# Two-layer modulated transformer with attention, gated recurrences and MLP

A Trainium2 kernel in Tile, and a series of changes to it. Each change is traced through the code, then its result is given.

The program is unrolled in Python for two layers: `start` loads the conditioning rows and six token tiles, `first` builds the modulated input `hT`, and generators then issue the projections, recurrences, attention and MLP. Each weight piece of [128, 1024] is loaded into a `wr` tile and split into a high and a low float32r part, and matmuls sum three products of such parts in PSUM. ScalarE, VectorE and GpSimd evacuate, normalise and gate, while queued generators in `side` are advanced in order by `step`. Working tiles share a few slots per tag (13 for `u`, 4 for `v`, 3 for `t`, 4 for `wr`), and PSUM is split into three `d`, two double-width `S` and one `q` tile. Tile derives the semaphores from the tile accesses, and a tile takes a slot only when every access to the slot's earlier holder has finished.

## The inputs

The reference program's inputs, by name, type and shape:

~~~text
x: float32 [1, 512, 1024]
c: float32 [1, 1024]
ctx: float32 [1, 256, 1024]
c_ctx: float32 [1024]
w_mod: float32 [2, 1024, 6144]
b_mod: float32 [2, 6144]
norm_gains: float32 [2, 4, 1024]
w_in: float32 [2, 1024, 10528]
a_sink: float32 [2, 8]
b_rel_bias: float32 [2, 8, 15, 31]
c_lower_bounds: float32 [2, 512]
c_norm: float32 [2, 128]
d_gate_up: float32 [2, 2, 16, 256]
d_gate_bias: float32 [2, 2, 256]
d_norm: float32 [2, 128]
w_branch: float32 [2, 4, 512, 1024]
w_out: float32 [2, 1024, 1024]
w_ff1: float32 [2, 1024, 4096]
w_ff2: float32 [2, 4096, 1024]
~~~

## The kernel

This version passes the check below. Parts that the changes do not touch are left out, as marked.

~~~python
from contextlib import ExitStack
import numpy as np
import concourse.bass as bass
import concourse.tile as tile
from concourse import mybir
F32 = mybir.dt.float32
F32R = mybir.dt.float32r
BF16 = mybir.dt.bfloat16
U8 = mybir.dt.uint8
AF = mybir.ActivationFunctionType
ALU = mybir.AluOpType
AX = mybir.AxisListType
D = 1024
NLAT = 512
NTOK = 768
DEPTH = 2
FF = 4096
EPS = 1e-6
NEG = -1e30
_SIZES = dict(a_q=512, a_k=128, a_v=128, b_q=512, b_k=512, b_v=512, c_q=512, c_ff=512, c_fb=512, c_i=512,
              c_g=512, d_q=256, d_k=256, d_v=512, gk_f=16, gk_b=16, d_g=512, merge=4096)
_OFF = {}
_o = 0
for _n, _s in _SIZES.items():
    _OFF[_n] = _o
    _o += _s
HALVES = ((0, 384), (384, 384))
LAT = ((0, 512),)
def run_all(gen):
    for _ in gen:
        pass
class Weights:
    NR, NH = 2, 4
    def __init__(self, b, wp, n):
        self.b, self.wp, self.n = b, wp, n
        self.specs = []
        self.pos = self.nsplit = self.ndma = self.freed = 0
        self.raw, self.parts = {}, {}
        self.pool_share = 0.0
        self.credit = 0.0
        self.extra = 0
        self.hold = False
    def dma(self):
        i = self.ndma
        t = self.b.w.tile([128, 1024], F32, tag="wr", name=f"wr{i}")
        self.b.nc.sync.dma_start(t, self.wp[i])
        self.raw[i] = t
        self.ndma += 1
    def split(self):
        i = self.nsplit
        nc = self.b.nc
        while self.ndma <= i:
            self.dma()
        raw = self.raw.pop(i)
        if self.extra < 0:
            hi, lo = self.b.v("wh", F32R), self.b.v("wl", F32R)
        else:
            hi = self.b.w.tile([128, 1024], F32R, tag="wh", name=f"wh{i}")
            lo = self.b.w.tile([128, 1024], F32R, tag="wl", name=f"wl{i}")
        nc.scalar.activation(hi, raw, AF.Copy)
        self.credit += self.pool_share
        if self.credit >= 1.0:
            self.credit -= 1.0
            nc.gpsimd.tensor_tensor(lo, raw, hi.bitcast(F32), op=ALU.subtract)
        else:
            nc.vector.tensor_tensor(lo, raw, hi.bitcast(F32), op=ALU.subtract)
        self.parts[i] = (hi, lo)
        self.nsplit += 1
        while not self.hold and self.ndma < min(self.n, self.nsplit + self.NR):
            self.dma()
    def fill(self):
        while not self.hold and self.nsplit < self.n and self.nsplit - self.freed < self.NH:
            self.split()
    def more(self):
        if self.nsplit < self.n:
            self.extra = -1
            self.split()
            self.extra = 0
    def next(self, spec):
        i = self.pos
        self.specs.append(spec)
        self.pos += 1
        if self.nsplit <= i:
            self.split()
        self.fill()
        return self.parts.pop(i)
    def done(self, n=1):
        self.freed += n
class Builder:
    def __init__(self, tc, a, np_pieces):
        self.tc, self.nc, self.a = tc, tc.nc, a
        self.np_pieces = np_pieces
        self.uid = 0
        self.side = []
        self.bank = 0
    def nm(self, s):
        self.uid += 1
        return f"{s}_{self.uid}"
    def u(self, name, dt=F32):
        return self.p.tile([128, 1536], dt, tag="u", name=self.nm(name))
    def v(self, name, dt=F32):
        return self.p.tile([128, 1024], dt, tag="v", name=self.nm(name))
    def small(self, shape, name, dt=F32):
        return self.sm.tile(shape, dt, tag="sm", name=self.nm(name))
    def t5(self, name):
        return self.p.tile([128, 512], F32, tag="t", name=self.nm(name))
    def psd(self, name="pd"):
        return self.pd.tile([128, 512], F32, tag="d", name=self.nm(name))
    def pss(self, name="ps"):
        return self.psS.tile([128, 1024], F32, tag="S", name=self.nm(name))
    def psq(self, name="pq"):
        return self.pq.tile([128, 512], F32, tag="q", name=self.nm(name))
    def step(self, n=1):
        for _ in range(n):
            while self.side:
                try:
                    next(self.side[0])
                    break
                except StopIteration:
                    self.side.pop(0)
    def drain(self, left=0):
        while len(self.side) > left:
            run_all(self.side.pop(0))
    def finish(self, gen):
        while gen in self.side:
            run_all(self.side.pop(0))
    def load(self, name, shape, src, after=None):
        t = self.cp.tile(shape, F32, name=name)
        if after is not None:
            self.nc.gpsimd.tensor_copy(t[(slice(None),) + (slice(0, 1),) * (len(shape) - 1)].rearrange(
                "p a b -> p (a b)") if len(shape) == 3 else t[:, 0:1], after)
        self.nc.gpsimd.dma_start(t, src)
        return t
    def consts_first(self):
        nc, a, cp = self.nc, self.a, self.cp
        self.ident = self.load("ident", [128, 128], a["ident"])
        self.ngT = self.load("ngT", [128, 4, 8], a["ngT"])
        self.bmod = self.load("bmod", [128, 2, 6, 8], a["bmod"])
        self.gbias = self.load("gbias", [128, 2, 4], a["gbias"])
        self.mhalf = cp.tile([128, 8], F32, name="mhalf")
        nc.gpsimd.memset(self.mhalf, -0.5)
        self.ones = cp.tile([128, 128], F32, name="ones")
        nc.gpsimd.memset(self.ones, 1.0)
        self.n1 = cp.tile([128, 4, 8], F32, name="n1")
        for l in range(2):
            for i, g in enumerate((1, 4)):
                nc.vector.scalar_tensor_tensor(self.n1[:, 2 * l + i], self.bmod[:, l, g], 1.0, self.ngT[:, 2 * l + i],
                                               op0=ALU.add, op1=ALU.mult)
    def consts(self):
        nc, a, cp, load = self.nc, self.a, self.cp, self.load
        after = self.mods[:, 1, 7, 0:1]
        self.gain = load("gain", [128, 4], a["gain"], after)
        lm = self.v("lmask")
        nc.gpsimd.tensor_copy(lm[:, 0:1], after)
        nc.gpsimd.dma_start(lm.rearrange("p (b t) -> p b t", b=8), a["lmask"])
        self.lmask = cp.tile([128, 8, 128], U8, name="lmask8")
        nc.vector.tensor_copy(self.lmask, lm.rearrange("p (b t) -> p b t", b=8))
        self.clb = load("clb", [128, 2, 4], a["clb"], after)
        self.rope = load("rope", [128, 2, 512], a["rope"], after)
        self.sink = load("sink", [128, 2, 8], a["sink"].partition_broadcast(128), after)
        am = self.t5("amask")
        nc.gpsimd.tensor_copy(am[:, 0:1], after)
        nc.gpsimd.dma_start(am[:, :256], a["amask"])
        self.amask = cp.tile([128, 256], BF16, name="amaskb")
        self.identb = cp.tile([128, 128], BF16, name="identb")
        nc.vector.tensor_copy(self.amask, am[:, :256])
        nc.vector.tensor_copy(self.identb, self.ident)
        lb = cp.tile([128, 6, 4], F32, name="lb")
        c0, c1 = self.clb[:, 0, :], self.clb[:, 1, :]
        nc.vector.tensor_tensor(lb[:, 0], c0, c1, op=ALU.max)
        nc.vector.tensor_tensor(lb[:, 1], c0, lb[:, 0], op=ALU.subtract)
        nc.vector.tensor_tensor(lb[:, 2], c1, lb[:, 0], op=ALU.subtract)
        nc.scalar.activation(lb[:, 1:3], lb[:, 1:3], AF.Exp)
        nc.vector.tensor_tensor(lb[:, 0], lb[:, 1], lb[:, 2], op=ALU.add)
        nc.vector.reciprocal(lb[:, 0], lb[:, 0])
        nc.vector.tensor_tensor(lb[:, 1], lb[:, 1], lb[:, 0], op=ALU.mult)
        nc.vector.tensor_tensor(lb[:, 2], lb[:, 2], lb[:, 0], op=ALU.mult)
        nc.vector.tensor_tensor(lb[:, 3], lb[:, 1], lb[:, 2], op=ALU.add)
        nc.vector.tensor_tensor(lb[:, 4], lb[:, 3], lb[:, 1], op=ALU.subtract)
        nc.vector.tensor_scalar(lb[:, 5], lb[:, 4], -1.0, 1.0, op0=ALU.mult, op1=ALU.add)
        self.lb, self.omlb = lb[:, 4], lb[:, 5]
    def mod_dot(self, t, cb, dst, junk):
        nc = self.nc
        for w, c in enumerate(cb):
            nc.vector.scalar_tensor_tensor(junk, t, 1.0, c, op0=ALU.mult, op1=ALU.mult, accum_out=dst[:, w:w + 1])
    def mod_end(self, l, g, nw, mods, k=slice(None)):
        nc = self.nc
        d = mods[:, g, k, :nw]
        n = d.shape[1]
        if g in (1, 4):
            i = 2 * l + (g == 4)
            ng, n1 = (t[:, i, k, None].to_broadcast([128, n, nw]) for t in (self.ngT, self.n1))
            nc.vector.tensor_tensor(d, d, ng, op=ALU.mult)
            nc.vector.tensor_tensor(d, d, n1, op=ALU.add)
        else:
            nc.vector.tensor_tensor(d, d, self.bmod[:, l, g, k, None].to_broadcast([128, n, nw]), op=ALU.add)
    def wmT(self, l, g, k):
        t = self.w.tile([128, 1024], F32, tag="wr", name=self.nm("wm"))
        self.nc.sync.dma_start(t, self.a["wmT"][l * 4 + (0, 1, None, 2, 3)[g], k])
        return t
    def mod_feature(self, groups, mods):
        nc = self.nc
        cb = [self.v("cb") for _ in range(max(n for _, _, n in groups))]
        for w, c in enumerate(cb):
            nc.sync.dma_start(c, self.cdram[w].partition_broadcast(128))
        junk = self.v("mj")
        jobs = [(l, g, nw, k) for l, g, nw in groups for k in range(8)]
        ts = [self.wmT(*jobs[0][:2], 0)]
        yield
        for i, (l, g, nw, k) in enumerate(jobs):
            if i + 1 < len(jobs):
                ts.append(self.wmT(*jobs[i + 1][:2], jobs[i + 1][3]))
            self.mod_dot(ts.pop(0), cb[:nw], mods[:, g, k], junk)
            if k == 7:
                self.mod_end(l, g, nw, mods)
            yield
    def mod_gate(self, l, g, nw, out):
        nc = self.nc
        acc = [self.v("macc") for _ in range(nw)]
        ng = self.u("ngb")[:, :1024]
        nc.sync.dma_start(ng, self.a["norm_gains"][l, 1 if g == 2 else 3].partition_broadcast(128))
        for w in range(nw):
            nc.gpsimd.memset(acc[w], 0.0)
            nc.sync.dma_start(acc[w][0:1, :], self.a["b_mod"][l:l + 1, g * 1024:(g + 1) * 1024])
        def piece(k):
            t = self.w.tile([128, 1024], F32, tag="wr", name=self.nm("wm"))
            nc.sync.dma_start(t, self.a["wmg"][l, g // 3, k])
            return t
        ts = [piece(0)]
        yield
        for k in range(8):
            if k < 7:
                ts.append(piece(k + 1))
            t = ts.pop(0)
            for w in range(nw):
                nc.vector.scalar_tensor_tensor(acc[w], t, self.sc[:, k, w:w + 1], acc[w], op0=ALU.mult, op1=ALU.add)
            yield
        for _ in range(4):
            yield
        for w in range(nw):
            ps = self.pss("gv")
            for h in range(2):
                nc.tensor.matmul(ps[:, h * 512:(h + 1) * 512], self.ones, acc[w][:, h * 512:(h + 1) * 512],
                                 start=True, stop=True)
            t = self.v("gvec")
            nc.vector.tensor_tensor(t, ps, ng, op=ALU.mult)
            out.append(t)
        yield
    def start(self):
        nc, cp, a = self.nc, self.cp, self.a
        cb = [self.v("cb") for _ in range(2)]
        for w in range(2):
            nc.sync.dma_start(cb[w], a["crow"][w].partition_broadcast(128))
        cvec = cp.tile([128, 8, 2], F32, name="cvec")
        nc.scalar.dma_start(cvec, a["cvec"])
        self.consts_first()
        sg = self.v("csig")
        for w in range(2):
            nc.scalar.activation(sg, cb[w], AF.Sigmoid)
            nc.vector.tensor_tensor(cb[w], cb[w], sg, op=ALU.mult)
        self.sc = cp.tile([128, 8, 2], F32, name="csilu")
        nc.scalar.activation(self.sc, cvec, AF.Sigmoid)
        nc.vector.tensor_tensor(self.sc, self.sc, cvec, op=ALU.mult)
        junk = self.v("mj")
        wm = [self.wmT(0, g, k) for k in range(2) for g in range(2)]
        src = self.x_src(0, 0)
        xs = []
        for t in range(6):
            xt = self.u("xt")[:, :1024]
            nc.scalar.dma_start(xt, src[t])
            xs.append(xt)
        ss = self.small([128, 8], "ss")
        hT = self.hT = self.new_hT()
        def mod(k):
            for g in range(2):
                self.mod_dot(wm.pop(0), cb, self.mods[:, g, k], junk)
                self.mod_end(0, g, 2, self.mods, slice(k, k + 1))
        def norm():
            for t, xt in enumerate(xs):
                jk = self.t5("sq")
                for h in range(2):
                    nc.scalar.activation(jk, xt[:, h * 512:(h + 1) * 512], AF.Square, accum_out=ss2[:, 2 * t + h:2 * t + h + 1])
                nc.gpsimd.tensor_tensor(ss[:, t:t + 1], ss2[:, 2 * t:2 * t + 1], ss2[:, 2 * t + 1:2 * t + 2], op=ALU.add)
                r = self.rstd(ss[:, t:t + 1], 1, 1.0 / D, nc.gpsimd)
                nc.scalar.activation(xt, xt, AF.Identity, scale=r)
        ss2 = self.small([128, 12], "ss2")
        def first(k):
            if k == 0:
                mod(0)
                norm()
            elif k < 7:
                wm.extend(self.wmT(0, g, k + 1) for g in range(2))
            if k < 7:
                mod(k + 1)
            px = self.pss("xT")
            for t, xt in enumerate(xs):
                nc.tensor.transpose(px[:, t * 128:(t + 1) * 128], xt[:, k * 128:(k + 1) * 128], self.ident)
            h = self.v("h0")[:, :NTOK]
            for w, (t0, t1) in enumerate(((0, NLAT), (NLAT, NTOK))):
                nc.scalar.activation(h[:, t0:t1], px[:, t0:t1], AF.Identity, scale=self.mods[:, 1, k, w:w + 1],
                                     bias=self.mods[:, 0, k, w:w + 1])
            nc.scalar.activation(hT[0][:, k], h, AF.Copy)
            nc.gpsimd.tensor_tensor(hT[1][:, k], h, hT[0][:, k].bitcast(F32), op=ALU.subtract)
            if k == 7:
                for w in range(2):
                    nc.sync.dma_start(self.cdram[w:w + 1], cb[w][0:1, :])
                self.consts()
        self.first = first
    def rstd(self, ss, n, scale, eng=None):
        nc = self.nc
        r = self.small([128, 8], "rstd")
        (eng or nc.vector).tensor_scalar(r[:, :n], ss, scale, EPS, op0=ALU.mult, op1=ALU.add)
        nc.gpsimd.tensor_tensor(r[:, :n], r[:, :n], self.mhalf[:, :n], op=ALU.pow)
        return r[:, :n]
    def norm_h(self, x, t, hT, sc, sh, urgent):
        nc = self.nc
        ss = self.small([128, 8], "ss")
# ... lines 318 to 338 left out
    def new_hT(self):
        return (self.hp.tile([128, 8, NTOK], F32R, tag="hh", name=self.nm("hTh")),
                self.hp.tile([128, 8, NTOK], F32R, tag="hl", name=self.nm("hTl")))
    def mm3(self, ps, whi, wlo, hhi, hlo, nk, M, t0, n, brk=True):
        nc = self.nc
        tot = 3 * nk
        i = 0
        for w, h in ((whi, hlo), (wlo, hhi), (whi, hhi)):
            for k in range(nk):
                nc.tensor.matmul(ps[:M, :n], w(k)[:, :M], h(k, t0, n), start=(i == 0), stop=(i == tot - 1))
                i += 1
                if brk and i == tot // 2:
                    yield
    def proj(self, l, *items):
        W = self.W
        hh, hl = self.hT
        ws = {}
        for r in range(max(len(it[1]) for it in items)):
            for i, (cols, halves, evac, M) in enumerate(items):
                if r >= len(halves):
                    continue
                if r == 0:
                    ws[i] = [w.rearrange("p (k c) -> p k c", k=8) for w in W.next(("in", l, tuple(cols)))]
                hi3, lo3 = ws[i]
                t0, n = halves[r]
                ps = self.psd()
                yield from self.mm3(ps, lambda k: hi3[:, k], lambda k: lo3[:, k],
                                    lambda k, t, m: hh[:, k, t:t + m], lambda k, t, m: hl[:, k, t:t + m], 8, M, t0, n)
                evac(ps, t0, n)
                if r == len(halves) - 1:
                    W.done()
                yield
    def proj_first(self, l, *items):
        nc, W = self.nc, self.W
        hh, hl = self.hT
        W.hold = True
        ws = [[w.rearrange("p (k c) -> p k c", k=8) for w in W.next(("in", l, tuple(it[0])))] for it in items]
        ps2 = self.pss("pd2")
        ps = [self.psd(), self.psd(), self.psd(), ps2[:, :512], ps2[:, 512:], self.psq()]
        jobs = [(i, t0, n) for i, it in enumerate(items) for t0, n in it[1]]
        self.first(0)
        for k in range(8):
            if k < 7:
                self.first(k + 1)
            for (i, t0, n), p in zip(jobs, ps):
                M = items[i][3]
                for x, (w_, h_) in enumerate(((0, hl), (1, hh), (0, hh))):
                    nc.tensor.matmul(p[:M, :n], ws[i][w_][:, k, :M], h_[:, k, t0:t0 + n],
                                     start=(k == 0 and x == 0), stop=(k == 7 and x == 2))
            yield
        for (i, t0, n), p in zip(jobs, ps):
            items[i][2](p, t0, n)
        W.done(len(items))
        W.hold = False
        yield
    def ev_copy(self, dst, scale=1.0):
        def f(ps, t0, n):
            self.nc.scalar.activation(dst[:, t0:t0 + n], ps[:, :n], AF.Copy, scale=scale)
        return f
    def ev_silu(self, dst):
        def f(ps, t0, n):
            self.nc.scalar.activation(dst[:, t0:t0 + n], ps[:, :n], AF.Sigmoid)
            self.nc.vector.tensor_tensor(dst[:, t0:t0 + n], dst[:, t0:t0 + n], ps[:, :n], op=ALU.mult)
        return f
    def ev_perm(self, dst, scale=1.0):
        def f(ps, t0, n):
            nl = min(n, NLAT - t0)
            o = dst[:, :NLAT].rearrange("p (c r) -> p r c", r=8)[:, t0 // 64:(t0 + nl) // 64, :]
            self.nc.scalar.activation(o, ps[:, :nl].rearrange("p (r c) -> p r c", c=64), AF.Copy, scale=scale)
            if nl < n:
                self.nc.scalar.activation(dst[:, NLAT:NLAT + n - nl], ps[:, nl:n], AF.Copy, scale=scale)
        return f
    @staticmethod
    def comb_ap(t, b, blk0, nblk, off=0):
        n = nblk * 128 // (2 * b)
        return bass.AP(t.tensor, t.offset + blk0 * 128, [t.ap[0], (2 * b, n), (NTOK + b, 2), (1, b)])
    def decay_ap(self, pt, pn, b, first, n):
        if first == "q":
            off, xs = 1, pn - 1
        else:
            off, xs = pn + 1, -(pn + 1)
        return bass.AP(pt.tensor, pt.offset + off, [pt.ap[0], (2, n), (xs, 2), (0, b)])
    def rec(self, l, R, ys):
# ... lines 422 to 425 left out
        QP = self.u("QP")
# ... lines 427 to 436 left out
        PT = self.u("PT")
        ptoff = 0
        pt, pn = F, NTOK
        AT = [self.v("AT") for _ in heads]
        for lev in range(8):
            b = 1 << (lev - 1) if lev else 0
            pss = []
            if lev:
                KC = self.v("KC")
# ... lines 446 to 480 left out
        ST = self.u("ST")
        ST4 = ST.rearrange("p (x j v) -> p x j v", x=2, j=6)
        for x in range(2):
# ... lines 484 to 487 left out
            KT = self.v("KT")
# ... lines 489 to 501 left out
        for hh, (r0, dk, zs) in enumerate(heads):
            ps = self.pss("o")
            rows = slice(r0, r0 + dk)
            for blk in range(nout):
                c = slice(blk * 128, (blk + 1) * 128)
                mm = [(AT[hh][:, c], zs[:, c])]
                for x in range(2):
                    j = seqs[x].index(blk)
                    if j:
                        mm.append((QP3[rows, 1 - x, c], ST4[rows, x, j]))
                for i, (lhs, rhs) in enumerate(mm):
                    nc.tensor.matmul(ps[:, c], lhs, rhs, start=(i == 0), stop=(i == len(mm) - 1))
            yield
            sq_ = self.v("osq")
            o3 = ps[:, :n].rearrange("p (k v) -> p k v", v=128)
            nc.scalar.activation(sq_[:, :n], ps[:, :n], AF.Square)
            ss = self.small([128, 8], "oss")
            nc.vector.tensor_reduce(ss[:, :nout], sq_[:, :n].rearrange("p (k v) -> p k v", v=128), op=ALU.add, axis=AX.X)
            r = self.rstd(ss[:, :nout], nout, 1.0 / 128)
            yield
# ... lines 522 to 526 left out
            for blk in range(nout):
                c = slice(blk * 128, (blk + 1) * 128)
                nc.tensor.transpose(pt2[:, c], on[:, c], self.ident)
            nc.vector.scalar_tensor_tensor(ys[hh][:, :n], pt2[:, :n], R["gain"], zs[:, NTOK:NTOK + n],
                                           op0=ALU.mult, op1=ALU.mult)
            yield
    def halves(self, l, ctx):
        return HALVES if (l == 0 or ctx) else LAT
    def cols(self, name, c0, n=128):
        o = _OFF[name] + c0
        return range(o, o + n)
    def d_gates(self, l, first):
        nc = self.nc
        z = self.u("zgk")
        gup = z[:, NTOK:NTOK + 256]
        nc.sync.dma_start(gup[:48], self.a["gup"][l])
        cols = list(self.cols("gk_f", 0, 16)) + [-1] * 16 + list(self.cols("gk_b", 0, 16)) + [-1] * 80
        def ev(ps, t0, n):
            nc.scalar.activation(z[:48, t0:t0 + n], ps[:48, :n], AF.Copy)
        yield from (self.proj if l else self.proj_first)(l, (cols, HALVES, ev, 48), *first)
        Fs = [self.u(f"F{p}") for p in range(2)]
        tmp = [self.u(f"Fe{p}") for p in range(2)]
        for p in range(2):
            for x in range(2):
                j = 1 - x
                for t0, n in HALVES:
                    ps = self.psd()
                    nc.tensor.matmul(ps[:, :n], gup[32 * j:32 * j + 16, p * 128:(p + 1) * 128],
                                     z[32 * j:32 * j + 16, t0:t0 + n], start=True, stop=True)
                    nc.scalar.activation(Fs[p][:, x * NTOK + t0:x * NTOK + t0 + n], ps[:, :n], AF.Identity,
                                         bias=self.gbias[:, l, j * 2 + p:j * 2 + p + 1])
                yield
        for p in range(2):
            nc.scalar.activation(tmp[p], Fs[p], AF.Abs)
        for p in range(2):
            nc.scalar.activation(tmp[p], tmp[p], AF.Exp, scale=-1.0)
        for p in range(2):
            nc.scalar.activation(tmp[p], tmp[p], AF.Ln, bias=1.0)
            nc.vector.scalar_tensor_tensor(Fs[p], Fs[p], 0.0, tmp[p], op0=ALU.min, op1=ALU.subtract)
        for p in range(2):
            nc.scalar.activation(Fs[p], Fs[p], AF.Exp, scale=1.0 / 16)
        self.dF = Fs
        yield
    def d_pair(self, l, p, ys):
        nc = self.nc
        KR, qk = self.u("KR"), self.u("qk")
        q, ksum = qk[:, :NTOK], qk[:, NTOK:]
        zs = [self.u(f"zs{i}") for i in range(2)]
        def ev_k(ps, t0, n):
            nc.scalar.activation(KR[:, t0:t0 + n], ps[:, :n], AF.Copy)
            nc.vector.tensor_copy(KR[:, NTOK + t0:NTOK + t0 + n], KR[:, t0:t0 + n])
            nc.scalar.activation(ksum[:, t0:t0 + n], ps[:, :n], AF.Copy, scale=2.0)
        few = self.halves(l, False)
        if l:
            few = ((0, 256), (256, 256))
        items = [(self.cols("d_k", p * 128), HALVES, ev_k, 128),
                 (self.cols("d_q", p * 128), few, self.ev_copy(q, 0.125), 128)]
        for i in range(2):
            items.append((self.cols("d_v", (2 * p + i) * 128), HALVES, self.ev_copy(zs[i]), 128))
        if p == 0:
            m = 3 if l else 2
            yield from self.d_gates(l, items[:m])
        else:
            m = 3
            yield from self.proj(l, *items[:m])
        for it in items[m:]:
            yield from self.proj(l, it)
        for i in range(2):
            yield from self.proj(l, (self.cols("d_g", (2 * p + i) * 128), self.halves(l, False),
                                     self.ev_silu(zs[i][:, NTOK:]), 128))
        R = dict(KR=KR, F=self.dF[p], q=q, ksum=ksum, heads=[(0, 64, zs[0]), (64, 64, zs[1])],
                 gain=self.gain[:, l * 2 + 1:l * 2 + 2])
        self.side.append(self.rec(l, R, ys))
    def c_head(self, l, h, ys):
        nc = self.nc
        KR, F, qk, zs = self.u("KR"), self.u("F"), self.u("qk"), self.u("zs")
        q, ksum = qk[:, :NTOK], qk[:, NTOK:]
        lb, om = self.lb[:, h:h + 1], self.omlb[:, h:h + 1]
        def ev_f(fx, kx):
            def f(ps, t0, n):
                fd = F[:, fx * NTOK + t0:fx * NTOK + t0 + n]
                kd = KR[:, kx * NTOK + t0:kx * NTOK + t0 + n]
                nc.scalar.activation(fd, ps[:, :n], AF.Sigmoid)
                nc.scalar.activation(kd, ps[:, :n], AF.Sigmoid, scale=-1.0)
                if l:
                    nc.vector.tensor_scalar(fd, fd, om, lb, op0=ALU.mult, op1=ALU.add)
                    nc.vector.tensor_scalar(kd, kd, om, None, op0=ALU.mult)
            return f
        yield from self.proj(l, (self.cols("c_ff", h * 128), HALVES, ev_f(1, 0), 128))
        yield from self.proj(l, (self.cols("c_fb", h * 128), HALVES, ev_f(0, 1), 128))
        nq = NTOK if l == 0 else NLAT
        nc.gpsimd.tensor_tensor(ksum[:, :nq], KR[:, :nq], KR[:, NTOK:NTOK + nq], op=ALU.add)
        yield from self.proj(l, (self.cols("c_i", h * 128), HALVES, self.ev_copy(zs), 128))
        yield from self.proj(l, (self.cols("c_q", h * 128), self.halves(l, False), self.ev_silu(q), 128))
        yield from self.proj(l, (self.cols("c_g", h * 128), self.halves(l, False), self.ev_silu(zs[:, NTOK:]), 128))
        R = dict(KR=KR, F=F, q=q, ksum=ksum, heads=[(0, 128, zs)], gain=self.gain[:, l * 2:l * 2 + 1])
        self.side.append(self.rec(l, R, ys))
    def rope_block(self, z):
        nc = self.nc
        t = self.t5("rs")
        nc.vector.stream_shuffle(t, z[:, :NLAT], [(i + 16) % 32 for i in range(32)])
        nc.gpsimd.tensor_tensor(t, t, self.rope[:, 1], op=ALU.mult)
        nc.vector.tensor_tensor(z[:, :NLAT], z[:, :NLAT], self.rope[:, 0], op=ALU.mult)
        nc.vector.tensor_tensor(z[:, :NLAT], z[:, :NLAT], t, op=ALU.add)
# ... lines 631 to 643 left out
    def softmax_tail(self, P, nb, ev):
        nc = self.nc
        pt = self.pss("pT")
        for j in range(nb):
            nc.tensor.transpose(pt[:, j * 128:(j + 1) * 128], P[:, j * 128:(j + 1) * 128], self.ident)
        PTs = self.v("PT")
        h = (nb // 2) * 128
        nc.vector.tensor_copy(PTs[:, :h], pt[:, :h])
        nc.scalar.activation(PTs[:, h:nb * 128], pt[:, h:nb * 128], AF.Copy)
        return PTs
    def a_att(self, l, q, k, v, ys):
# ... lines 655 to 670 left out
        def qk(i, h):
# ... lines 672 to 699 left out
            P = self.v("aP")
            nc.scalar.activation(P[:, :n], ps[:, :n], AF.Exp, bias=nm[:, h:h + 1], accum_out=ls[:, h:h + 1])
            state[(i, h)] = (P, kb)
        def tr(i, h):
            P, kb = state[(i, h)]
            state[(i, h)] = (self.softmax_tail(P, len(kb), None), kb)
        def pv(i, h):
            PTs, kb = state.pop((i, h))
            g = h // 4
            if h == 0:
                blocks[i][2] = self.psq("aO")
            O = blocks[i][2]
            for j, kk in enumerate(kb):
                nc.tensor.matmul(O[:, h * 64:(h + 1) * 64], PTs[:, j * 128:(j + 1) * 128],
                                 v[:, kk * 128 + g * 64:kk * 128 + g * 64 + 64], start=(j == 0), stop=(j == len(kb) - 1))
            if h == 7:
                fin(i)
        def fin(i):
            nm, ls, O = blocks.pop(i)
            es = self.small([128, 8], "aes")
            nc.vector.tensor_tensor(es, nm, self.sink[:, l], op=ALU.add)
            nc.scalar.activation(es, es, AF.Exp)
            nc.vector.tensor_tensor(es, es, ls, op=ALU.add)
            nc.vector.reciprocal(es, es)
            y = self.t5("ay")
            nc.vector.tensor_tensor(y.rearrange("p (h d) -> p h d", h=8), O.rearrange("p (h d) -> p h d", h=8),
                                    es[:, :, None].to_broadcast([128, 8, 64]), op=ALU.mult)
            done.append((i, y))
        def out(i, y):
            pt = self.pss("ayT")
            for kb in range(4):
                nc.tensor.transpose(pt[:, kb * 128:(kb + 1) * 128], y[:, kb * 128:(kb + 1) * 128], self.ident)
            for kb in range(4):
                nc.scalar.activation(ys[kb][:, i * 128:(i + 1) * 128], pt[:, kb * 128:(kb + 1) * 128], AF.Copy)
# ... lines 734 to 749 left out
    VOFF = (0, 64, 128, 192, 256, 320, 384, 512, 640)
    WIN = (0, 64, 192, 256)
    def b_proj(self, l, p, ys):
        qk, zv = self.u("bqk"), self.u("bzv")
        q, k, z = qk[:, :NTOK], qk[:, NTOK:], zv[:, :NTOK]
        yield from self.proj(l, (self.cols("b_v", p * 128), HALVES, self.ev_perm(z), 128))
        yield from self.proj(l, (self.cols("b_k", p * 128), HALVES, self.ev_perm(k), 128))
        yield from self.proj(l, (self.cols("b_q", p * 128), self.halves(l, False), self.ev_perm(q, 0.125), 128))
        self.side.append(self.b_att(l, p, q, k, z, ys[p]))
    def b_att(self, l, p, q, k, z, y):
# ... lines 760 to 762 left out
        V = self.u("bV")
# ... lines 764 to 775 left out
        O = {}
        def qk(h, jj):
            rows = slice(64 * h, 64 * h + 64)
            ps = self.pss("bS")
            P = self.v("bP")
# ... lines 781 to 803 left out
        def tr(h, jj):
            P, nb = st[(h, jj)]
            st[(h, jj)] = (self.softmax_tail(P, 2 * nb, None), nb)
# ... lines 807 to 823 left out
        def fin(jj):
            r = self.small([128, 4], "brl")
            nc.vector.reciprocal(r, ls[:, jj * 4:jj * 4 + 4])
            t = self.t5("by")
            nc.vector.tensor_tensor(t[:, :256].rearrange("p (j d) -> p j d", j=4),
                                    O.pop(jj)[:, :256].rearrange("p (j d) -> p j d", j=4),
                                    r[:, :, None].to_broadcast([128, 4, 64]), op=ALU.mult)
            done.append((jj, t))
        def out(jj, t):
            pt = self.pss("byT")
            for i in range(2):
                nc.tensor.transpose(pt[:, i * 128:(i + 1) * 128], t[:, i * 128:(i + 1) * 128], self.ident)
            if jj == 2:
                nc.scalar.activation(y[:, NLAT:NTOK], pt[:, :256], AF.Copy)
            else:
                o = y[:, :NLAT].rearrange("p (r c) -> p c r", c=64)[:, jj * 32:(jj + 1) * 32, :]
                nc.scalar.activation(o, pt[:, :256].rearrange("p (c r) -> p c r", r=8), AF.Copy)
# ... lines 841 to 855 left out
        yield
    def split_y(self, ys, n, scale=None):
        nc = self.nc
        out = []
        for y in ys:
            t = self.u("ysp", F32R)
            nc.scalar.activation(t[:, :n], y[:, :n], AF.Copy)
            nc.vector.tensor_tensor(t[:, NTOK:NTOK + n], y[:, :n], t[:, :n].bitcast(F32), op=ALU.subtract)
            out.append(t)
        return out
# ... lines 866 to 904 left out
    def go(self, gen, rate=1):
        c = 0.0
        for _ in gen:
            c += rate
            while c >= 1:
                self.step()
                c -= 1
    def layer(self, l):
# ... lines 913 to 952 left out
        def last(i):
            t = self.u("accsp", F32R)
            nc.scalar.activation(t[:, :n], acc[i][:, :n], AF.Copy, scale=0.5)
            nc.vector.scalar_tensor_tensor(t[:, NTOK:NTOK + n], acc[i][:, :n], 0.5, t[:, :n].bitcast(F32),
                                           op0=ALU.mult, op1=ALU.subtract)
            accsp.append(t)
        G = []
# ... lines 960 to 964 left out
    def x_src(self, l, stage):
        a = self.a
        if l == 0 and stage == 0:
            return [a["x"][t * 128:(t + 1) * 128, :] for t in range(4)] + \
                   [a["ctx"][t * 128:(t + 1) * 128, :] for t in range(2)]
        t_ = self.xdram[l * 2 + stage - 1]
        return [t_[t * 128:(t + 1) * 128, :] for t in range(6)]
    def w_out(self, l, accsp, ntile, G):
# ... lines 973 to 1014 left out
        self.hT = hT
    def resid(self, l, t, xt, y0, y1, ss, dst, hT, grp, urgent):
        nc = self.nc
        r = self.rstd(ss, 1, 1.0 / D)
# ... lines 1019 to 1051 left out
    def mlp(self, l, ntile):
# ... lines 1053 to 1055 left out
        NB = FF // 128
        src, dst = self.x_src(l, 1), (self.x_src(1, 0) if l == 0 else None)
        ss = self.small([128, 12], "mss")
        G = []
        groups = [(2 * i, 2) for i in range(NB // 2 - 2)] + [(NB - 4, 4)]
        gts = {}
        def up(lo, n, halves=self.halves(l, False)):
            for i in range(lo, lo + n):
                gts.update((yield from self.ff1(l, [i], halves)))
        def up_first(n):
            gts.update((yield from self.ff1(l, range(n), HALVES if l == 0 else ((0, 256), (256, 256)))))
        def down(lo, n, first, last):
# ... lines 1068 to 1072 left out
            for t in range(ntile):
# ... lines 1074 to 1083 left out
                if first:
                    nc.scalar.activation(d, ps, AF.Copy)
                elif not last:
                    nc.vector.tensor_tensor(d, d, ps, op=ALU.add)
                else:
                    self.step()
                    g = G[0 if t < 4 else 1]
                    xt = self.u("xt")
                    nc.sync.dma_start(xt[:, :1024], src[t])
                    for h in range(2):
                        c = slice(h * 512, (h + 1) * 512)
                        nc.vector.tensor_tensor(d[:, c], d[:, c], ps[:, c], op=ALU.add)
                        nc.scalar.activation(xt[:, 1024:], d[:, c], AF.Square,
                                             accum_out=ss[:, 2 * t + h:2 * t + h + 1])
                        nc.gpsimd.tensor_tensor(d[:, c], d[:, c], g[:, c], op=ALU.mult)
                    s1 = self.small([128, 8], "s1")
                    nc.vector.tensor_tensor(s1[:, 0:1], ss[:, 2 * t:2 * t + 1], ss[:, 2 * t + 1:2 * t + 2], op=ALU.add)
                    d_ = dst[t] if l == 0 else self.a["out"][t * 128:(t + 1) * 128, :]
                    self.side.append(self.resid(l, t, xt, d[:, :512], d[:, 512:], s1[:, 0:1], d_, hTn, 0, t >= ntile - 2))
                    self.step()
                yield
            W.done(n)
            for e in range(n):
                del gts[lo + e]
            if last:
                self.hT = hTn
        self.go(up_first(4))
        if l == 0:
            self.side.append(self.mod_feature([(1, 0, 2), (1, 1, 2), (1, 3, 1), (1, 4, 1)], self.mods1))
        self.side.append(self.mod_gate(l, 5, nw, G))
        for i, (lo, n) in enumerate(groups):
            last = i == len(groups) - 1
            if not last and i:
                self.go(up(*groups[i + 1]), 0.45)
            if last:
                self.drain()
                run_all(down(lo, n, False, True))
            else:
                self.go(down(lo, n, i == 0, False), 0.45)
        self.drain()
    def build(self):
        tc, nc, a = self.tc, self.nc, self.a
        with ExitStack() as es:
            def pool(name, bufs, **kw):
                return es.enter_context(tc.tile_pool(name=name, bufs=bufs, **kw))
            PS = dict(space=bass.MemoryType.PSUM)
            self.pd = pool("pd", 3, **PS)
            self.psS = pool("psS", 2, **PS)
            self.pq = pool("pq", 1, **PS)
            self.cp = pool("cp", 1)
            self.hp = pool("hp", 1)
            self.w = Pools(es, tc, dict(wr=4, wh=4, wl=4))
            self.sm = pool("sm", 16)
            dr = pool("dr", 1, space=bass.MemoryType.DRAM)
            self.xdram = [dr.tile([NTOK, D], F32, name=f"xd{i}") for i in range(3)]
            self.p = Pools(es, tc, dict(u=13, v=4, t=3))
            self.W = Weights(self, a["wp"], self.np_pieces)
            self.mods = self.cp.tile([128, 6, 8, 2], F32, name="mods0")
            self.mods1 = self.cp.tile([128, 6, 8, 2], F32, name="mods1")
            self.cdram = dr.tile([2, D], F32, name="cdram")
            self.start()
            for l in range(DEPTH):
                self.layer(l)
            assert self.W.pos == self.W.n, (self.W.pos, self.W.n)
class Pools:
    def __init__(self, es, tc, bufs):
        self.pools = {k: es.enter_context(tc.tile_pool(name="p" + k, bufs=n)) for k, n in bufs.items()}
    def tile(self, shape, dt, tag, name):
        return self.pools[tag].tile(shape, dt, tag=tag, name=name)
def _pack(specs, inp):
    w_in, w_branch = inp["w_in"], inp["w_branch"]
    w_out, w_ff1, w_ff2 = inp["w_out"], inp["w_ff1"], inp["w_ff2"]
    out = np.zeros((len(specs), 128, 1024), np.float32)
    for i, s in enumerate(specs):
        kind, l = s[0], s[1]
        if kind == "in":
            cols = s[2]
            dst = out[i].reshape(128, 8, 128)
            c = 0
            while c < len(cols):
                e = c + 1
                if cols[c] < 0:
                    c = e
                    continue
                while e < len(cols) and cols[e] == cols[e - 1] + 1:
                    e += 1
                dst[:, :, c:e] = w_in[l][:, cols[c]:cols[c] + e - c].reshape(8, 128, e - c).transpose(1, 0, 2)
                c = e
        elif kind == "ff1":
            out[i].reshape(128, 8, 128)[:] = w_ff1[l][:, s[2] * 128:(s[2] + 1) * 128].reshape(8, 128, 128).transpose(1, 0, 2)
        elif kind == "ff2":
# ... lines 1175 to 1225 left out
def _arrays(inp, specs):
    g = np.asarray
    A = dict(_consts())
# ... lines 1229 to 1251 left out
_SHAPES = dict(x=(512, 1024), ctx=(256, 1024), cvec=(128, 8, 2), b_mod=(2, 6144), norm_gains=(2, 4, 1024),
# ... lines 1253 to 1256 left out
N_PIECES = 342
def _program():
    import concourse.bacc as bacc
    nc = bacc.Bacc("TRN2", target_bir_lowering=False, num_devices=1)
    a = {}
    for k, s in dict(_SHAPES, wp=(N_PIECES, 128, 1024)).items():
        a[k] = nc.dram_tensor("in_" + k, s, F32, kind="ExternalInput").ap()
    a["out"] = nc.dram_tensor("out_x", (NLAT, D), F32, kind="ExternalOutput").ap()
    with tile.TileContext(nc) as tc:
        b = Builder(tc, a, N_PIECES)
        b.build()
    return nc, b.W.specs
def kernel(**inputs):
    from concourse.bass_utils import run_bass_kernel_spmd
    inp = {k: np.asarray(v) for k, v in inputs.items()}
    nc, specs = _program()
    arrays = {"in_" + k: v for k, v in _arrays(inp, specs).items()}
    r = run_bass_kernel_spmd(nc, [arrays], core_ids=[0])
    return np.asarray(r.results[0]["out_x"]).reshape(1, NLAT, D)
~~~

## The check

Each version is built for the chip and then run in the instruction-level simulator with its race detector on. The run must end, and the outputs must be finite and agree with the reference within bounds. A version can fail by a data race (a PSUM bank conflict among them), a semaphore race, a deadlock, NaN or inf, wrong values, a read of memory that it has not written, or a refusal by the build. The simulator fills memory that was never written with NaN and refuses most reads of bytes that still belong to an earlier tile. Tile gives a tile its slot at its first write; tiles of one tag take their slots in the order in which the code first writes them, while other ready work may be reordered; a deadlock over slots is found when the kernel is built.

## Change 1, to the kernel above

~~~diff
--- before.py
+++ after.py
@@ -267,8 +267,10 @@
         xs = []
         for t in range(6):
             xt = self.u("xt")[:, :1024]
-            nc.scalar.dma_start(xt, src[t])
+            nc.sync.dma_start(xt, src[t])
             xs.append(xt)
+            if t < 2:
+                wm.extend(self.wmT(0, g, t + 1) for g in range(2) if len(wm) < 4)
         ss = self.small([128, 8], "ss")
         hT = self.hT = self.new_hT()
         def mod(k):
~~~

The six `xt` loads in `start` move from the scalar DMA queue to the sync queue, with a conditional `wm.extend` after each of the first two. Two things are to be checked: whether `wm` holds the `wmT` tiles in the order in which `mod` pops them, and whether no DMA ahead of the `xt` loads on the sync queue waits for a slot whose release needs those loads.

`wm = [self.wmT(0, g, k) for k in range(2) for g in range(2)]` leaves four entries before the loop over `t`: the pair of k = 0, then the pair of k = 1. The added generator tests `len(wm) < 4`, which is false at t = 0 and at t = 1, so it loads nothing. `first(0)` pops two tiles in `mod(0)` and two in `mod(1)`. Each `first(k)` from 1 to 6 appends the pair of k + 1 to an empty list and `mod(k + 1)` pops it. Sixteen tiles are loaded and sixteen popped, each under its own k.

Ahead of the `xt` loads the sync queue has two `cb` loads and four `wmT` loads. They take two of four `v` slots and four of four `wr` slots, all unused before, so none waits for a release. The six `xt` tiles take six of thirteen `u` slots. The next printed `wr` tiles are the weight pieces of `proj_first`; they stand behind `xt`, and they wait for `mod(0)` and `mod(1)`, which read `wm` and `cb` but not `xt`. The queue therefore moves on.

Verdict: it passes the check.

Result: the version passed the check.

## Change 2, to the kernel above

This one passes the check and is taken as given; a later change starts from it.

~~~diff
--- before.py
+++ after.py
@@ -124,11 +124,8 @@
     def finish(self, gen):
         while gen in self.side:
             run_all(self.side.pop(0))
-    def load(self, name, shape, src, after=None):
-        t = self.cp.tile(shape, F32, name=name)
-        if after is not None:
-            self.nc.gpsimd.tensor_copy(t[(slice(None),) + (slice(0, 1),) * (len(shape) - 1)].rearrange(
-                "p a b -> p (a b)") if len(shape) == 3 else t[:, 0:1], after)
+    def load(self, name, shape, src, dt=F32):
+        t = self.cp.tile(shape, dt, name=name)
         self.nc.gpsimd.dma_start(t, src)
         return t
     def consts_first(self):
@@ -136,7 +133,6 @@
         self.ident = self.load("ident", [128, 128], a["ident"])
         self.ngT = self.load("ngT", [128, 4, 8], a["ngT"])
         self.bmod = self.load("bmod", [128, 2, 6, 8], a["bmod"])
-        self.gbias = self.load("gbias", [128, 2, 4], a["gbias"])
         self.mhalf = cp.tile([128, 8], F32, name="mhalf")
         nc.gpsimd.memset(self.mhalf, -0.5)
         self.ones = cp.tile([128, 128], F32, name="ones")
@@ -148,18 +144,16 @@
                                                op0=ALU.add, op1=ALU.mult)
     def consts(self):
         nc, a, cp, load = self.nc, self.a, self.cp, self.load
-        after = self.mods[:, 1, 7, 0:1]
-        self.gain = load("gain", [128, 4], a["gain"], after)
+        self.gbias = load("gbias", [128, 2, 4], a["gbias"])
+        self.gain = load("gain", [128, 4], a["gain"])
         lm = self.v("lmask")
-        nc.gpsimd.tensor_copy(lm[:, 0:1], after)
         nc.gpsimd.dma_start(lm.rearrange("p (b t) -> p b t", b=8), a["lmask"])
         self.lmask = cp.tile([128, 8, 128], U8, name="lmask8")
         nc.vector.tensor_copy(self.lmask, lm.rearrange("p (b t) -> p b t", b=8))
-        self.clb = load("clb", [128, 2, 4], a["clb"], after)
-        self.rope = load("rope", [128, 2, 512], a["rope"], after)
-        self.sink = load("sink", [128, 2, 8], a["sink"].partition_broadcast(128), after)
+        self.clb = load("clb", [128, 2, 4], a["clb"])
+        self.rope = load("rope", [128, 2, 512], a["rope"])
+        self.sink = load("sink", [128, 2, 8], a["sink"].partition_broadcast(128))
         am = self.t5("amask")
-        nc.gpsimd.tensor_copy(am[:, 0:1], after)
         nc.gpsimd.dma_start(am[:, :256], a["amask"])
         self.amask = cp.tile([128, 256], BF16, name="amaskb")
         self.identb = cp.tile([128, 128], BF16, name="identb")
~~~

## Change 3, on top of change 1

~~~diff
--- before.py
+++ after.py
@@ -42,7 +42,10 @@
         self.hold = False
     def dma(self):
         i = self.ndma
-        t = self.b.w.tile([128, 1024], F32, tag="wr", name=f"wr{i}")
+        if self.hold:
+            t = self.b.u("wr")[:, :1024]
+        else:
+            t = self.b.w.tile([128, 1024], F32, tag="wr", name=f"wr{i}")
         self.b.nc.sync.dma_start(t, self.wp[i])
         self.raw[i] = t
         self.ndma += 1
@@ -141,11 +144,6 @@
         nc.gpsimd.memset(self.mhalf, -0.5)
         self.ones = cp.tile([128, 128], F32, name="ones")
         nc.gpsimd.memset(self.ones, 1.0)
-        self.n1 = cp.tile([128, 4, 8], F32, name="n1")
-        for l in range(2):
-            for i, g in enumerate((1, 4)):
-                nc.vector.scalar_tensor_tensor(self.n1[:, 2 * l + i], self.bmod[:, l, g], 1.0, self.ngT[:, 2 * l + i],
-                                               op0=ALU.add, op1=ALU.mult)
     def consts(self):
         nc, a, cp, load = self.nc, self.a, self.cp, self.load
         after = self.mods[:, 1, 7, 0:1]
@@ -249,20 +247,27 @@
     def start(self):
         nc, cp, a = self.nc, self.cp, self.a
         cb = [self.v("cb") for _ in range(2)]
-        for w in range(2):
-            nc.sync.dma_start(cb[w], a["crow"][w].partition_broadcast(128))
+        nc.sync.dma_start(cb[0], a["crow"][0].partition_broadcast(128))
+        wm = [self.wmT(0, 0, 0)]
+        nc.sync.dma_start(cb[1], a["crow"][1].partition_broadcast(128))
+        wm.append(self.wmT(0, 1, 0))
         cvec = cp.tile([128, 8, 2], F32, name="cvec")
         nc.scalar.dma_start(cvec, a["cvec"])
         self.consts_first()
-        sg = self.v("csig")
         for w in range(2):
+            sg = self.v("csig")
             nc.scalar.activation(sg, cb[w], AF.Sigmoid)
             nc.vector.tensor_tensor(cb[w], cb[w], sg, op=ALU.mult)
         self.sc = cp.tile([128, 8, 2], F32, name="csilu")
         nc.scalar.activation(self.sc, cvec, AF.Sigmoid)
-        nc.vector.tensor_tensor(self.sc, self.sc, cvec, op=ALU.mult)
+        nc.gpsimd.tensor_tensor(self.sc, self.sc, cvec, op=ALU.mult)
+        self.n1 = cp.tile([128, 4, 8], F32, name="n1")
+        for l in range(2):
+            for i, g in enumerate((1, 4)):
+                n1 = self.n1[:, 2 * l + i]
+                nc.gpsimd.tensor_scalar(n1, self.bmod[:, l, g], 1.0, 1.0, op0=ALU.mult, op1=ALU.add)
+                nc.gpsimd.tensor_tensor(n1, n1, self.ngT[:, 2 * l + i], op=ALU.mult)
         junk = self.v("mj")
-        wm = [self.wmT(0, g, k) for k in range(2) for g in range(2)]
         src = self.x_src(0, 0)
         xs = []
         for t in range(6):
@@ -284,8 +289,13 @@
                     nc.scalar.activation(jk, xt[:, h * 512:(h + 1) * 512], AF.Square, accum_out=ss2[:, 2 * t + h:2 * t + h + 1])
                 nc.gpsimd.tensor_tensor(ss[:, t:t + 1], ss2[:, 2 * t:2 * t + 1], ss2[:, 2 * t + 1:2 * t + 2], op=ALU.add)
                 r = self.rstd(ss[:, t:t + 1], 1, 1.0 / D, nc.gpsimd)
-                nc.scalar.activation(xt, xt, AF.Identity, scale=r)
+                if t % 2:
+                    nc.vector.tensor_scalar(xt, xt, r, None, op0=ALU.mult)
+                else:
+                    nc.scalar.activation(xt, xt, AF.Identity, scale=r)
         ss2 = self.small([128, 12], "ss2")
+        norm()
+        wm.extend(self.wmT(0, g, 2) for g in range(2))
         def first(k):
             if k == 0:
                 mod(0)
@@ -373,7 +383,7 @@
     def proj_first(self, l, *items):
         nc, W = self.nc, self.W
         hh, hl = self.hT
-        W.hold = True
+        W.hold, W.pool_share = True, 0.5
         ws = [[w.rearrange("p (k c) -> p k c", k=8) for w in W.next(("in", l, tuple(it[0])))] for it in items]
         ps2 = self.pss("pd2")
         ps = [self.psd(), self.psd(), self.psd(), ps2[:, :512], ps2[:, 512:], self.psq()]
@@ -391,7 +401,7 @@
         for (i, t0, n), p in zip(jobs, ps):
             items[i][2](p, t0, n)
         W.done(len(items))
-        W.hold = False
+        W.hold, W.pool_share = False, 1.0
         yield
     def ev_copy(self, dst, scale=1.0):
         def f(ps, t0, n):
@@ -546,7 +556,11 @@
         def ev(ps, t0, n):
             nc.scalar.activation(z[:48, t0:t0 + n], ps[:48, :n], AF.Copy)
         yield from (self.proj if l else self.proj_first)(l, (cols, HALVES, ev, 48), *first)
-        Fs = [self.u(f"F{p}") for p in range(2)]
+        self.dF = [self.u(f"F{p}") for p in range(2)]
+        self.side.append(self.d_decays(l, z, self.dF))
+    def d_decays(self, l, z, Fs):
+        nc = self.nc
+        gup = z[:, NTOK:NTOK + 256]
         tmp = [self.u(f"Fe{p}") for p in range(2)]
         for p in range(2):
             for x in range(2):
@@ -567,7 +581,6 @@
             nc.vector.scalar_tensor_tensor(Fs[p], Fs[p], 0.0, tmp[p], op0=ALU.min, op1=ALU.subtract)
         for p in range(2):
             nc.scalar.activation(Fs[p], Fs[p], AF.Exp, scale=1.0 / 16)
-        self.dF = Fs
         yield
     def d_pair(self, l, p, ys):
         nc = self.nc
@@ -1138,7 +1151,7 @@
             self.sm = pool("sm", 16)
             dr = pool("dr", 1, space=bass.MemoryType.DRAM)
             self.xdram = [dr.tile([NTOK, D], F32, name=f"xd{i}") for i in range(3)]
-            self.p = Pools(es, tc, dict(u=13, v=4, t=3))
+            self.p = Pools(es, tc, dict(u=13, v=4, t=4))
             self.W = Weights(self, a["wp"], self.np_pieces)
             self.mods = self.cp.tile([128, 6, 8, 2], F32, name="mods0")
             self.mods1 = self.cp.tile([128, 6, 8, 2], F32, name="mods1")
~~~

Start-up is reordered: held weight loads use `u` tiles, `norm()` and the third `wmT` pair are issued before `first`, work moves between engines, and `d_decays` becomes a side generator. Two things are to be checked: whether every `mod(k)` pops from `wm` the tiles loaded for that same k, and whether the `u` tiles taken in `Weights.dma` get slots without waiting on work behind them.

`start` now loads the k = 0 pair beside the `cb` loads, and the line that built four tiles is gone. At t = 0 `len(wm)` is 2 and then 3, so the k = 1 pair is appended; at t = 1 it is 4 and nothing is. After `norm()` comes the k = 2 pair, so six tiles wait.

`first(0)` pops the pairs of 0 and 1. `first(1)` still extends by k + 1, a second k = 2 pair, and `mod(2)` pops the first. `first(2)` appends k = 3, but `mod(3)` pops the spare k = 2 pair. From there `mod(k)` uses the tiles of k - 1 up to k = 7, and the k = 7 pair is never popped. Five of eight blocks get a shift and scale computed from another block's weights, which `first` applies in writing `hT`.

The held pieces are three `u` tiles after six `xt` and `zgk`, ten printed first writes for thirteen slots. `norm()` runs twice, but its second pass meets rows of mean square near one and scales them by nearly one. The shifted modulation makes the output wrong.

Verdict: it gives wrong values.

Result: the version gave wrong values.

~~~text
output 0 (1, 512, 1024): relative error 2.767e-01 (under 2e-2 is asked for); farthest at (0, 179, 412): 1.5019192695617676 for -2.323986053466797
~~~

## Change 4, on top of change 2

This one passes the check and is taken as given; some later changes start from it.

~~~diff
--- before.py
+++ after.py
@@ -276,7 +276,7 @@
                     nc.scalar.activation(jk, xt[:, h * 512:(h + 1) * 512], AF.Square, accum_out=ss2[:, 2 * t + h:2 * t + h + 1])
                 nc.gpsimd.tensor_tensor(ss[:, t:t + 1], ss2[:, 2 * t:2 * t + 1], ss2[:, 2 * t + 1:2 * t + 2], op=ALU.add)
                 r = self.rstd(ss[:, t:t + 1], 1, 1.0 / D, nc.gpsimd)
-                nc.scalar.activation(xt, xt, AF.Identity, scale=r)
+                nc.scalar.activation(xt, xt, AF.Copy, scale=r)
         ss2 = self.small([128, 12], "ss2")
         def first(k):
             if k == 0:
~~~

## Change 5, on top of change 4

~~~diff
--- before.py
+++ after.py
@@ -578,13 +578,10 @@
         for i in range(2):
             items.append((self.cols("d_v", (2 * p + i) * 128), HALVES, self.ev_copy(zs[i]), 128))
         if p == 0:
-            m = 3 if l else 2
-            yield from self.d_gates(l, items[:m])
+            yield from self.d_gates(l, items[:3])
         else:
-            m = 3
-            yield from self.proj(l, *items[:m])
-        for it in items[m:]:
-            yield from self.proj(l, it)
+            yield from self.proj(l, *items[:3])
+        yield from self.proj(l, items[3])
         for i in range(2):
             yield from self.proj(l, (self.cols("d_g", (2 * p + i) * 128), self.halves(l, False),
                                      self.ev_silu(zs[i][:, NTOK:]), 128))
~~~

`d_pair` now passes three items to `d_gates` in both layers, so `proj_first` also takes the first `d_v` projection in layer 0. Two things are to be checked: whether the four weight pieces held at once in `proj_first` fit the `wr`, `wh` and `wl` slots, and whether the list `ps` there has an accumulator for every entry of `jobs`.

`d_gates` puts its own column item before the three it receives, so in layer 0 `proj_first` calls `W.next` four times. With `W.hold` set, nothing is split or loaded beyond these four pieces, and they fill four of four `wh` and four of four `wl` slots. Their `wr` tiles follow the four `wm` tiles, which `mod(0)` and `mod(1)` release without needing a weight. The pieces fit.

Each of the four items has two halves, so `jobs` has eight entries: gates, `d_k`, `d_q` and the first `d_v`. The list `ps` has six: three `self.psd()`, two halves of `ps2` and one `self.psq()`. Both loops run over `zip(jobs, ps)`, which stops after six without complaint.

Entries seven and eight, the two halves of `d_v`, get no matmul and no evacuation. Their `self.ev_copy(zs[0])` never runs, and of `items` only `items[3]`, which fills `zs[1]`, goes to `proj`. `rec` takes `zs[0]` as the values of its first head and multiplies `zs[:, c]`. Its first 768 columns never received the projection, so that head's output is wrong.

Verdict: it gives wrong values.

Result: the version gave wrong values.

~~~text
output 0 (1, 512, 1024): relative error 1.440e-01 (under 2e-2 is asked for); farthest at (0, 255, 262): -1.4214214086532593 for 0.565731406211853
~~~

## Change 6, to the kernel above

~~~diff
--- before.py
+++ after.py
@@ -249,13 +249,15 @@
     def start(self):
         nc, cp, a = self.nc, self.cp, self.a
         cb = [self.v("cb") for _ in range(2)]
-        for w in range(2):
-            nc.sync.dma_start(cb[w], a["crow"][w].partition_broadcast(128))
+        nc.sync.dma_start(cb[0], a["crow"][0].partition_broadcast(128))
+        wm = [self.wmT(0, 0, 0)]
+        nc.sync.dma_start(cb[1], a["crow"][1].partition_broadcast(128))
+        wm.append(self.wmT(0, 1, 0))
         cvec = cp.tile([128, 8, 2], F32, name="cvec")
         nc.scalar.dma_start(cvec, a["cvec"])
         self.consts_first()
-        sg = self.v("csig")
         for w in range(2):
+            sg = self.v("csig")
             nc.scalar.activation(sg, cb[w], AF.Sigmoid)
             nc.vector.tensor_tensor(cb[w], cb[w], sg, op=ALU.mult)
         self.sc = cp.tile([128, 8, 2], F32, name="csilu")
~~~

`start` interleaves the two `cb` loads with two early `wmT` loads and takes a separate `csig` tile for each `w`. Two things are to be checked: whether the `v` slots suffice for both `cb` tiles, both `csig` tiles and `mj` in first-write order, and whether `mod` pops the `wmT` tiles of its own `k` given the later assignment to `wm`.

The `v` tag has four slots. The first writes run `cb[0]`, `cb[1]`, the `csig` of w = 0 and the `csig` of w = 1, which fill them. The fifth is `mj`, first written in `mod(0)`. It needs one `csig` slot, and the last reader of the first `csig` is `nc.vector.tensor_tensor(cb[w], cb[w], sg, op=ALU.mult)` for w = 0. That multiply waits for a `cb` load and a sigmoid, and for nothing of `mj`. While `cb` and `mj` are held, the `h0` tiles follow one another in the other `csig` slot, each freed by its copy and subtraction into `hT`.

The two early `wmT` tiles are dropped when the kept line `wm = [self.wmT(0, g, k) for k in range(2) for g in range(2)]` rebinds `wm`. The only access to each is its own load, so its `wr` slot is free when that load ends. Six first writes therefore pass through four slots. The new list has k = 0 and k = 1; `first(0)` pops both pairs, and every later `first(k)` up to 6 appends and pops the pair of k + 1. Each `mod` reads its own block.

Verdict: it passes the check.

Result: the version passed the check.

## Change 7, on top of change 4

~~~diff
--- before.py
+++ after.py
@@ -124,8 +124,11 @@
     def finish(self, gen):
         while gen in self.side:
             run_all(self.side.pop(0))
-    def load(self, name, shape, src, dt=F32):
-        t = self.cp.tile(shape, dt, name=name)
+    def load(self, name, shape, src, after=None):
+        t = self.cp.tile(shape, F32, name=name)
+        if after is not None:
+            self.nc.gpsimd.tensor_copy(t[(slice(None),) + (slice(0, 1),) * (len(shape) - 1)].rearrange(
+                "p a b -> p (a b)") if len(shape) == 3 else t[:, 0:1], after)
         self.nc.gpsimd.dma_start(t, src)
         return t
     def consts_first(self):
@@ -578,13 +581,10 @@
         for i in range(2):
             items.append((self.cols("d_v", (2 * p + i) * 128), HALVES, self.ev_copy(zs[i]), 128))
         if p == 0:
-            m = 3 if l else 2
-            yield from self.d_gates(l, items[:m])
+            yield from self.d_gates(l, items[:3])
         else:
-            m = 3
-            yield from self.proj(l, *items[:m])
-        for it in items[m:]:
-            yield from self.proj(l, it)
+            yield from self.proj(l, *items[:3])
+        yield from self.proj(l, items[3])
         for i in range(2):
             yield from self.proj(l, (self.cols("d_g", (2 * p + i) * 128), self.halves(l, False),
                                      self.ev_silu(zs[i][:, NTOK:]), 128))
@@ -1102,9 +1102,9 @@
             if last:
                 self.hT = hTn
         self.go(up_first(4))
+        self.side.append(self.mod_gate(l, 5, nw, G))
         if l == 0:
             self.side.append(self.mod_feature([(1, 0, 2), (1, 1, 2), (1, 3, 1), (1, 4, 1)], self.mods1))
-        self.side.append(self.mod_gate(l, 5, nw, G))
         for i, (lo, n) in enumerate(groups):
             last = i == len(groups) - 1
             if not last and i:
~~~

`load` regains its optional `after` argument, `d_pair` always passes three items to `d_gates`, and `mlp` queues `mod_gate` ahead of `mod_feature`. Two things are to be checked: whether `ps` in `proj_first` has an accumulator for every entry of `jobs`, and whether the `v` slots hold the `gvec` tiles in `G` together with the `cb` and `mj` tiles of `mod_feature`.

In layer 0 `proj_first` receives four items of two halves, so `jobs` has eight entries. `ps` has six accumulators: three `psd`, two halves of `ps2`, one `psq`. `zip(jobs, ps)` drops both halves of the first `d_v`. That is a fault of values, seen only when the program runs; slots are settled when it is built, so the second place is met first. `load` with `after=None` changes nothing.

`step` works on `self.side[0]`, so `mod_gate` ends before `mod_feature` starts. It leaves two `gvec` tiles in `G`, whose only printed reader is the multiply by `g[:, c]` in the last `down`. `mod_feature` writes two `cb` tiles, and all four `v` slots are held. `mj` is the fifth.

Without `mj` no `mod_dot` runs, so the `wmT` tiles are not released, and four of the 32 fill the four `wr` slots. The next weight piece waits for a `wr` slot; the last `down` waits for `d`, which sums products of those later pieces; the `gvec` tiles wait for that `down`; `mj` waits for them. The circle is closed.

Verdict: it deadlocks.

Result: the version deadlocked.

~~~text
DeadlockException: Deadlock detected!
Tile mj_1248_11527 (needed by I-11597, InstTensorScalarPtr from kernel.py::182) is waiting for a slot of tag 'v' of pool 'pv' (bufs=4); all of that tag's slots are held by cb_1246_11523, cb_1247_11524, gvec_1241_11486, gvec_1243_11491.
Tile wr131_11726 (needed by I-11727, InstDMACopy from kernel.py::46) is waiting for a slot of tag 'wr' of pool 'pwr' (bufs=4); all of that tag's slots are held by wm_1249_11528, wm_1254_11595, wm_1257_11627, wm_1263_11701.
If the tiles on a line above must be live at the same time, raise bufs= for their tag or give some of them another tag.
  line 1266, in kernel: nc, specs = _program()
  line 1259, in _program: with tile.TileContext(nc) as tc:
~~~

## Change 8, on top of change 4

~~~diff
--- before.py
+++ after.py
@@ -578,13 +578,10 @@
         for i in range(2):
             items.append((self.cols("d_v", (2 * p + i) * 128), HALVES, self.ev_copy(zs[i]), 128))
         if p == 0:
-            m = 3 if l else 2
-            yield from self.d_gates(l, items[:m])
+            yield from self.d_gates(l, items[:3])
         else:
-            m = 3
-            yield from self.proj(l, *items[:m])
-        for it in items[m:]:
-            yield from self.proj(l, it)
+            yield from self.proj(l, *items[:3])
+        yield from self.proj(l, items[3])
         for i in range(2):
             yield from self.proj(l, (self.cols("d_g", (2 * p + i) * 128), self.halves(l, False),
                                      self.ev_silu(zs[i][:, NTOK:]), 128))
@@ -1102,9 +1099,9 @@
             if last:
                 self.hT = hTn
         self.go(up_first(4))
+        self.side.append(self.mod_gate(l, 5, nw, G))
         if l == 0:
             self.side.append(self.mod_feature([(1, 0, 2), (1, 1, 2), (1, 3, 1), (1, 4, 1)], self.mods1))
-        self.side.append(self.mod_gate(l, 5, nw, G))
         for i, (lo, n) in enumerate(groups):
             last = i == len(groups) - 1
             if not last and i:
~~~

`d_pair` passes three items to `d_gates` in both layers, and `mlp` queues `mod_gate` ahead of `mod_feature`. Two things are to be checked: whether `mod_feature` can take its `cb` and `mj` tiles from the `v` slots while the `gvec` tiles in `G` await the last `down`, and whether `proj_first` computes and evacuates every entry of `jobs` with the tiles in `ps`.

`mod_gate` now stands ahead of `mod_feature` in `side`, which `step` and `drain` work through from the front. It ends by writing one `gvec` tile per `w`; layer 0 has six token tiles and `G[0 if t < 4 else 1]` reads two. These hold two of four `v` slots until the last `down` multiplies `d[:, c]` by `g[:, c]`. `mod_feature` then loads two `cb` tiles into the other two, to be read by its jobs. Its `mj` has no slot.

`mod_dot` writes `junk`, so no job executes and no `wmT` tile is released. The loads still go ahead until four of them hold all four `wr` slots. The weight pieces of later groups come through the same tag and stop there. Without them the sums in `d` stay incomplete, the last `down` cannot multiply, both `gvec` tiles stay held, and `mj` never starts.

`proj_first` has a second fault: eight entries in `jobs` against six accumulators in `ps`, so `zip` skips the first `d_v`. It would spoil values at run time, but the deadlock already stops the build.

Verdict: it deadlocks.

Result: the version deadlocked.

~~~text
DeadlockException: Deadlock detected!
Tile mj_1248_11527 (needed by I-11597, InstTensorScalarPtr from kernel.py::179) is waiting for a slot of tag 'v' of pool 'pv' (bufs=4); all of that tag's slots are held by cb_1246_11523, cb_1247_11524, gvec_1241_11486, gvec_1243_11491.
Tile wr131_11726 (needed by I-11727, InstDMACopy from kernel.py::46) is waiting for a slot of tag 'wr' of pool 'pwr' (bufs=4); all of that tag's slots are held by wm_1249_11528, wm_1254_11595, wm_1257_11627, wm_1263_11701.
If the tiles on a line above must be live at the same time, raise bufs= for their tag or give some of them another tag.
  line 1263, in kernel: nc, specs = _program()
  line 1256, in _program: with tile.TileContext(nc) as tc:
~~~
